# A change to a kernel

A Trainium2 kernel in Tile. Each change is traced through the code before it is run; then its result is given, and at the end why.

## The inputs

From the reference program:

~~~python
D_MODEL = 1024
BATCH = 1
SEQ = 1024
DEPTH = 2
N_MIXERS = 2
N_MLSTM_LAYERS = (DEPTH + 1) // 2
N_CONV_LAYERS = DEPTH // 2
MLSTM_INNER = 2 * D_MODEL
MLSTM_HEADS = 4
MLSTM_HEAD_DIM = MLSTM_INNER // MLSTM_HEADS
QKV_BLOCK = 4
MLSTM_CONV = 4
CHUNK = 64
CONF_KERNEL = 31
D_FF = 2816
FFN_CONV = 3
EPS = 1e-6
kernel_name = "hybrid_mlstm_conformer_convffn_adaln"
_first_inputs = setup_inputs
_narrow_inputs = setup_inputs
~~~

The reference program's inputs, by name, type and shape:

~~~text
x: float32 [1, 1024, 1024]
c: float32 [1, 1024]
ada_w: float32 [2, 1024, 6144]
ada_b: float32 [2, 6144]
norm_mix_g: float32 [2, 1024]
norm_ffn_g: float32 [2, 1024]
final_g: float32 [1024]
mlstm_w_up: float32 [1, 1024, 4096]
mlstm_conv_w: float32 [1, 4, 2048]
mlstm_conv_b: float32 [1, 2048]
mlstm_wq: float32 [1, 512, 4, 4]
mlstm_wk: float32 [1, 512, 4, 4]
mlstm_wv: float32 [1, 512, 4, 4]
mlstm_w_if: float32 [1, 6144, 8]
mlstm_b_if: float32 [1, 8]
mlstm_ln_w: float32 [1, 2048]
mlstm_skip: float32 [1, 2048]
mlstm_w_down: float32 [1, 2048, 1024]
conf_w_pw1: float32 [1, 1024, 2048]
conf_b_pw1: float32 [1, 2048]
conf_dw_w: float32 [1, 31, 1024]
conf_dw_b: float32 [1, 1024]
conf_ln_g: float32 [1, 1024]
conf_ln_b: float32 [1, 1024]
conf_w_pw2: float32 [1, 1024, 1024]
conf_b_pw2: float32 [1, 1024]
ffn_w_up: float32 [2, 1024, 5632]
ffn_conv_w: float32 [2, 3, 5632]
ffn_conv_b: float32 [2, 5632]
ffn_w_down: float32 [2, 2816, 1024]
~~~

## The kernel

This version passes the check below. Parts that the changes do not touch are left out, as marked.

~~~python
from contextlib import ExitStack
from itertools import chain
import concourse.bass as bass
import concourse.tile as tile
from concourse import mybir
from concourse._compat import with_exitstack
F32 = mybir.dt.float32
F32R = mybir.dt.float32r
AF = mybir.ActivationFunctionType
ALU = mybir.AluOpType
PSUM = bass.MemoryType.PSUM
DRAM = bass.MemoryType.DRAM
P = 128
D = 1024
S = 1024
DEPTH = 2
KB = D // P
HS = 512
NHALF = S // HS
INNER = 2048
IB = INNER // P
HEADS = 4
CB = IB // HEADS
DH = INNER // HEADS
NJ = S // P
FF = 2816
FB = FF // P
MK = 4
CK = 31
FK = 3
EPS = 1e-6
BIG = 1.0e30
GUARD_MAX = 1.0e17
PAR = {}
# ... lines 35 to 58 left out
NPAR = _n
CON = {}
# ... lines 61 to 64 left out
NCON = _n
ON_PE = (1, 3, 5, 7)
@with_exitstack
def trunk(ctx, tc, a):
    nc = tc.nc
    v, sc, gp, pe = nc.vector, nc.scalar, nc.gpsimd, nc.tensor
    dma = nc.sync.dma_start
    main = ctx.enter_context(tc.tile_pool(name="main", bufs=1))
    hpool = ctx.enter_context(tc.tile_pool(name="hpool", bufs=16))
    wpool = ctx.enter_context(tc.tile_pool(name="wpool", bufs=3))
    tpool = ctx.enter_context(tc.tile_pool(name="tpool", bufs=4))
    psum = ctx.enter_context(tc.tile_pool(name="psum", bufs=8, space=PSUM))
    dpool = ctx.enter_context(tc.tile_pool(name="dpool", bufs=1, space=DRAM))
    def phase(name, bufs=1, side=None):
        return tc.tile_pool(name=name, bufs=bufs, side=side, reuse_waits="tile")
    uid = [0]
    def nm(s):
        uid[0] += 1
        return f"{s}_{uid[0]}"
    def ps(shape=(P, HS)):
        return psum.tile(list(shape), F32, tag="ps", name=nm("ps"), padded_shape=[P, HS])
    def t512(dt=F32, tag="t512"):
        return tpool.tile([P, HS], dt, tag=tag, name=nm(tag))
    par = main.tile([P, NPAR], F32, name="par")
    dma(par, a["par"])
    con = main.tile([P, NCON], F32, name="con")
    dma(con, a["con"])
    def pv(name, *idx):
        o, w = PAR[name]
        i = 0
        dims = {
            "ada_b": (DEPTH, 48),
            "gmix": (DEPTH, KB),
            "gffn": (DEPTH, KB),
            "mcw": (MK, IB),
            "fcw": (DEPTH, FK, 2 * FB),
            "fcb": (DEPTH, 2 * FB),
            "dww": (CK, KB),
        }.get(name, (w,))
        for n, k in zip(dims, idx):
            i = i * n + k
        left = 1
        for n in dims[len(idx):]:
            left *= n
            i *= n
        return par[:, o + i : o + i + left]
    def cv(name):
        o, w = CON[name]
        return con[:, o : o + w]
    ones = main.tile([P, P], F32, name="ones")
    gp.memset(ones, 1.0)
    epst = main.tile([P, 1], F32, name="epst")
    gp.memset(epst, EPS)
    ident = cv("ident")
    x_ = []
    mod = main.tile([P, DEPTH, 48], F32, name="mod")
    sclA = main.tile([P, DEPTH, 2, KB], F32, name="sclA")
    ada_ = []
    def raw_tile():
        return wpool.tile([P, 1024], F32, tag="raw", name=nm("raw"))
    def ada_block(layer, b):
        crep, pool = ada_
        w = pool.tile([P, D], F32, tag="ada", name=nm("ada"), bufs=3)
        dma(w, a["ada"][layer, b])
        v.scalar_tensor_tensor(w, w, 1.0, crep, ALU.mult, ALU.mult, accum_out=mod[:, layer, b : b + 1])
        v.tensor_tensor(mod[:, layer, b : b + 1], mod[:, layer, b : b + 1], pv("ada_b", layer, b), ALU.add)
    def scale_of(layer, which, k0, k1):
        g = pv("gmix" if which == 0 else "gffn", layer)
        b = 24 * which + 8
        v.scalar_tensor_tensor(
            sclA[:, layer, which, k0:k1], mod[:, layer, b + k0 : b + k1], 1.0, g[:, k0:k1], ALU.add, ALU.mult
        )
    def ada_part(layer, part):
        for k in range(KB):
            ada_block(layer, 8 * part + k)
        if part in (1, 4):
            scale_of(layer, part // 3, 0, KB)
    def split(raw, out_hi, out_lo):
        sc.copy(out_hi, raw)
        v.tensor_tensor(out_lo, raw, out_hi.bitcast(F32), ALU.subtract)
    def load_weight(src, tag="wu", pool=wpool, bufs=3):
        r = raw_tile()
        dma(r, src)
        w = pool.tile([P, 2, 1024], F32R, tag=tag, name=nm(tag), bufs=bufs)
        split(r, w[:, 0], w[:, 1])
        return w
    PASS = ((0, 0), (0, 1), (1, 0))
    def proj_k(o, w, acts, k, nk):
        for n, (i, j) in enumerate(PASS):
            pe.matmul(
                o,
                w[:, i, k * P : (k + 1) * P],
                acts[k][:, j, :],
                start=k == 0 and n == 0,
                stop=k == nk - 1 and n == 2,
            )
    def proj(w, acts):
        o = ps()
        for k in range(len(acts)):
            proj_k(o, w, acts, k, len(acts))
        return o
    def rms_scale(x, h, on_pe=False):
        c0 = h * HS
        o = ps()
        if on_pe:
            for k in range(KB):
                s = t512()
                sc.activation(s, x[:, k, c0 : c0 + HS], AF.Square)
                pe.matmul(o, ones, s, start=k == 0, stop=k == KB - 1)
        else:
            acc = t512()
            sc.activation(acc, x[:, 0, c0 : c0 + HS], AF.Square)
            for k in range(1, KB):
                s = t512()
                sc.activation(s, x[:, k, c0 : c0 + HS], AF.Square)
                v.tensor_tensor(acc, acc, s, ALU.add)
            pe.matmul(o, ones, acc, start=True, stop=True)
        r = t512()
        sc.activation(r, o, AF.Sqrt, scale=1.0 / D, bias=epst)
        v.reciprocal(r, r)
        return r
    def htile():
        return hpool.tile([P, 2, HS], F32R, tag="h", name=nm("h"))
    class Norm:
        def __init__(self, x, layer, which, first=None):
            self.args = x, layer, which, first
            self.acts = [None] * NHALF
        def half(self, h):
            if self.acts[h] is not None:
                return self.acts[h]
            x, layer, which, first = self.args
            self.acts[h] = [htile() for _ in range(KB)]
            c0 = h * HS
            r = rms_scale(x, h, on_pe=first is not None)
            for k in range(KB):
                if first is not None and h == 0:
                    first(k)
                A = sclA[:, layer, which, k : k + 1]
                sh = mod[:, layer, 24 * which + k : 24 * which + k + 1]
                t = t512()
                v.scalar_tensor_tensor(t, x[:, k, c0 : c0 + HS], A, r, ALU.mult, ALU.mult)
                hl = self.acts[h][k]
                sc.activation(hl[:, 0], t, AF.Identity, bias=sh)
                v.scalar_tensor_tensor(hl[:, 1], t, sh, hl[:, 0].bitcast(F32), ALU.add, ALU.subtract)
            return self.acts[h]
    def up_stream(srcs, half, lead=3, ws=()):
        ws = dict(enumerate(ws))
        def load(i):
            if i < len(srcs) and i not in ws:
                ws[i] = load_weight(srcs[i])
        for i in range(lead):
            load(i)
        got = []
        for h in range(NHALF):
            acts = half(h)
            os = [ps() for _ in range(lead)]
            for k in range(KB):
                for i in range(lead):
                    proj_k(os[i], ws[i], acts, k, KB)
            got += [(i, h, o) for i, o in enumerate(os)]
        yield from got
        for i in range(lead, len(srcs)):
            load(i)
            load(i + 1)
            for h in range(NHALF):
                yield i, h, proj(ws[i], half(h))
    def conv_tile(pool, nk):
        u = pool.tile([P, nk - 1 + S], F32, tag="u", name=nm("u"), bufs=3)
        gp.memset(u[:, : nk - 1], 0.0)
        return u
    def causal_conv(pool, u, o, h, taps, bias, nk, bufs):
        c0 = h * HS
        sc.copy(u[:, nk - 1 + c0 : nk - 1 + c0 + HS], o)
        c = pool.tile([P, HS], F32, tag="c", name=nm("c"), bufs=bufs)
        sc.activation(c, o, AF.Identity, scale=taps[nk - 1], bias=bias)
        for i in range(nk - 2, -1, -1):
            v.scalar_tensor_tensor(c, u[:, i + c0 : i + c0 + HS], taps[i], c, ALU.mult, ALU.add)
        return c
    def residual(o, gate, m, c0):
        xs = x_[0][:, m, c0 : c0 + HS]
        v.scalar_tensor_tensor(xs, o, gate, xs, ALU.mult, ALU.add)
    def down_one(ws, ins, layer, part, m, h):
        o = ps()
        n, last = 0, 3 * len(ws) - 1
        for w, p in zip(ws, ins):
            for i, j in PASS:
                pe.matmul(o, w[:, i, m * P : (m + 1) * P], p[:, j, :], start=n == 0, stop=n == last)
                n += 1
        residual(o, mod[:, layer, 8 * part + m : 8 * part + m + 1], m, h * HS)
    def down_half(ws, ins, layer, part, h):
        for m in range(KB):
            down_one(ws, ins, layer, part, m, h)
    def ffn(layer, normed, following):
        with phase(nm("ffn"), 2) as fp:
            u, c, p = {}, {}, {}
            carry = fp.tile([P, 4, FK - 1], F32, name=nm("carry"), bufs=1)
            def conv_half(b, h, o):
                taps = [pv("fcw", layer, t, b) for t in range(FK)]
                c[b, h] = causal_conv(fp, u[b], o, h, taps, pv("fcb", layer, b), FK, 4)
                j = b % FB
                if (j, h) in c and (FB + j, h) in c:
                    g, val = c.pop((j, h)), c.pop((FB + j, h))
                    sc.activation(g, g, AF.Silu)
                    v.tensor_tensor(val, g, val, ALU.mult)
                    p[j, h] = fp.tile([P, 2, HS], F32R, tag="p", name=nm("p"), bufs=6)
                    split(val, p[j, h][:, 0], p[j, h][:, 1])
            def downs(js):
                return [load_weight(a["fdown"][layer, j], "wd", fp, 2) for j in js]
            def flush(j):
                ws = downs((j, j + 1))
                for m in range(KB):
                    for h in range(NHALF):
                        down_one(ws, [p[j, h], p[j + 1, h]], layer, 5, m, h)
            order = [b for j in range(FB) for b in (j, FB + j)]
            cut = 2 * (FB - 2)
            for i, h, o in up_stream([a["fup"][layer, b] for b in order[:cut]], normed.half):
                b = order[i]
                if h == 0:
                    u[b] = conv_tile(fp, FK)
                conv_half(b, h, o)
                if h == NHALF - 1 and b >= FB and b % 2 == FB % 2 and b > FB:
                    flush(b - FB - 2)
            tail = (FB - 4, FB - 2)
            for h in range(NHALF):
                for i, b in enumerate(order[cut:]):
                    o = proj(load_weight(a["fup"][layer, b]), normed.half(h))
                    if h and i == 0:
                        following()
                    u[b] = conv_tile(fp, FK)
                    edge = u[b][:, HS : HS + FK - 1]
                    if h:
                        gp.tensor_copy(edge, carry[:, i])
                    conv_half(b, h, o)
                    if not h:
                        gp.tensor_copy(carry[:, i], edge)
                for j in tail:
                    down_half(downs((j, j + 1)), [p[j, h], p[j + 1, h]], layer, 5, h)
    def mlstm(normed, keep, k1, es1, es_x0):
        xc_d = [dpool.tile([P, S], F32, name=f"xc_d{j}") for j in range(IB)]
        sz_d = [dpool.tile([P, S], F32, name=f"sz_d{j}") for j in range(IB)]
        hn_d = [dpool.tile([P, S], F32, name=f"hn_d{j}") for j in range(IB)]
        v_d = [dpool.tile([NJ, P, DH], F32, name=f"v_d{h}") for h in range(HEADS)]
        rows_d = dpool.tile([2, HEADS, S], F32, name="rows_d")
        if True:
            m4 = keep.tile([P, 2, IB, 4], F32, name="m4")
            biases = keep.tile([P, HEADS, NJ, NJ], F32, name="biases")
            vmean = keep.tile([P, HEADS, NJ], F32, name="vmean")
            mask4 = cv("mask4")
            g2 = k1.tile([P, IB, 9], F32, name="g2")
            g1r = k1.tile([P, 2, IB, 8], F32R, name="g1r")
            gst = [k1.tile([P, P], F32R, name=f"gst{i}") for i in range(2)]
            for g in gst:
                gp.memset(g.bitcast(F32), 0.0)
            grow = k1.tile([16, S], F32, name="grow")
            gtok = k1.tile([P, NJ, 8], F32, name="gtok")
            stream = up_stream([a["mup"][j] for j in range(2 * IB)], normed.half, 2)
            stream = chain([next(stream)], stream)
            with phase("m0", 1) as mp:
                wxt = mp.tile([P, IB * 4 * 4 + 3 * IB * 8 * 4], F32, name="wxt")
                dma(wxt, a["wx"])
                wkx = wxt[:, : IB * 16].rearrange("p (j i o) -> p j i o", j=IB, i=4)
                wif = [
                    wxt[:, IB * 16 + n * IB * 32 : IB * 16 + (n + 1) * IB * 32].rearrange(
                        "p (j g o) -> p j g o", j=IB, g=8
                    )
# ... lines 330 to 333 left out
                def fold(out, wsmall, wide, n):
                    b = wsmall.rearrange("p j (u o) -> p j u o", u=1).broadcast_to([P, IB, n, 4])
                    v.tensor_tensor(wide, wide, b, ALU.mult)
                    v.tensor_reduce(out, wide, mybir.AxisListType.X, ALU.add)
                wk4 = mp.tile([P, IB, 4], F32, name="wk4", bufs=1)
                dma(wk4, a["wk"])
                g1 = mp.tile([P, IB, 8], F32, name="g1", bufs=1)
                g1k = mp.tile([P, IB, 8], F32, name="g1k", bufs=1)
                mm = mp.tile([P, IB, 4], F32, name="mm", bufs=1)
# ... lines 343 to 347 left out
                fold(mm, wq, wkx, 4)
                v.tensor_scalar(mm, mm, float(DH) ** -0.5, None, ALU.mult)
                m4r = mp.tile([P, 2, IB, 4], F32R, name="m4r", bufs=1)
                split(mm, m4r[:, 0], m4r[:, 1])
                v.tensor_copy(m4, m4r.bitcast(F32))
                split(g1, g1r[:, 0], g1r[:, 1])
            es_x0.close()
            with ExitStack() as es:
                mp = es.enter_context(phase("m1", 2))
                def post(j, u, xc, xr):
                    gs = gst[j % 2]
                    gp.tensor_copy(gs[:, 0:8], g1r[:, 0, j, :].bitcast(F32))
                    gp.tensor_copy(gs[:, 8:16], g1r[:, 1, j, :].bitcast(F32))
                    for h in range(NHALF):
                        sl = slice(h * HS, (h + 1) * HS)
                        og = ps()
                        pe.matmul(og, gs, xr[h][:, 0], start=True, stop=False)
                        pe.matmul(og, gs, xr[h][:, 1], start=False, stop=True)
                        if j == 0:
                            v.tensor_copy(grow[:, sl], og[:16, :])
                        else:
                            v.tensor_tensor(grow[:, sl], og[:16, :], grow[:, sl], ALU.add)
                    bv = mp.tile([P, 137], F32, tag="bv", name=nm("bv"))
                    gp.tensor_tensor(
# ... lines 372 to 377 left out
                    vt = mp.tile([P, NJ, P], F32, tag="vt", name=nm("vt"))
# ... lines 379 to 402 left out
                for i, h, o in stream:
                    if h == 0:
                        us[i] = conv_tile(mp, MK)
                        xcs[i] = mp.tile([P, S], F32, tag="xc", name=nm("xc"))
# ... lines 407 to 411 left out
                    xr = mp.tile([P, 2, HS], F32R, tag="xr", name=nm("xr"), bufs=4)
# ... lines 413 to 421 left out
                def gates():
# ... lines 423 to 435 left out
                    gord = gpool.tile([P, 8, NJ], F32, name="gord", bufs=1)
# ... lines 437 to 442 left out
                    R = HEADS * NJ
                    rt = lambda n, w=P: gpool.tile([R, w], F32, name=n, bufs=1)
# ... lines 445 to 468 left out
                    row = gpool.tile([1, 2, HEADS, NJ], F32, name="grow2", bufs=1)
# ... lines 470 to 474 left out
                    mrow = gpool.tile([1, HEADS, NJ + 1], F32, name="mrow", bufs=1)
# ... lines 476 to 480 left out
                    mpc = gpool.tile([1, HEADS, NJ], F32, name="mpc", bufs=1)
# ... lines 482 to 493 left out
                    v.tensor_scalar(tmp, tmp, GUARD_MAX, None, ALU.min)
                    dma(rows_d[1].rearrange("h (j t) -> (h j) t", t=P), tmp)
                    kt = gpool.tile([1, HEADS, NJ * NJ], F32, name="kt", bufs=1)
                    v.memset(kt, 0.0)
                    for d in range(1, NJ):
                        n = NJ - d
                        step = NJ + 1
                        dst = kt[:, :, d : d + step * (n - 1) + 1 : step]
                        src = kt[:, :, d - 1 : d - 1 + step * (n - 1) + 1 : step]
                        v.tensor_tensor(dst, src, row[:, 0, :, d - 1 : NJ - 1], ALU.add)
                    yield
                    ok = ps()
                    pe.matmul(
                        ok[:, : HEADS * NJ * NJ],
                        ones[:1, :],
                        kt.rearrange("p h n -> p (h n)"),
                        start=True,
                        stop=True,
                    )
                    at = gpool.tile([P, R], F32, name="gat", bufs=1)
                    oa = ps()
                    pe.transpose(oa[:, :R], A, ident[:R, :R])
                    v.tensor_copy(at, oa[:, :R])
                    v.tensor_tensor(
# ... lines 518 to 523 left out
                for i, h, o in stream:
                    j = i - IB
                    if h == 0:
                        sz = gpool.tile([P, S], F32, tag="sz", name=nm("sz"))
                    sc.activation(sz[:, h * HS : (h + 1) * HS], o, AF.Silu)
                    if h == NHALF - 1:
                        dma(sz_d[j], sz)
                        next(gate_steps, None)
                        for b in range(5 * j, 5 * j + 5):
                            ada_block(*((0, 16 + b) if b < 32 else (1, b - 32)))
                scale_of(0, 1, 0, KB)
                scale_of(1, 0, 0, KB)
                scale_of(1, 1, 0, KB)
            es1.close()
            with phase("m2", 2) as mp:
                spilled = (hn_d, xc_d, sz_d)
                early = {}
                def tail(n):
                    early[n, 0] = gated(n, 0, spilled, htile())
                    early[n, 1] = gated(n, 1, spilled, htile())
                finish = attention(mp, xc_d, v_d, hn_d, rows_d, m4, biases, vmean, tail)
                g = [[], []]
                def half(h):
                    for j in range(len(g[h]), KB):
                        if (j, h) not in early:
                            early[j, h] = gated(j, h, spilled, htile())
                        g[h].append(early[j, h])
                    return g[h]
                stream = up_stream([a["mdown"][m] for m in range(KB)], half, 2)
                stream = chain([next(stream)], stream)
                finish()
        return stream, spilled
    def attention(mp, xc_d, v_d, hn_d, rows_d, m4, biases, vmean, tail):
        mask4 = cv("mask4")
        nJ = HS // P
        heads, units = {}, {}
        def load_keys(hd):
            xr, ms = [], []
            for cc in range(CB):
                j = hd * CB + cc
                m = mp.tile([P, 2, P], F32R, tag="ms", name=nm("ms"), bufs=4)
                for i in range(2):
                    gp.tensor_tensor(
                        m[:, i].rearrange("p (n o) -> p n o", o=4),
                        m4[:, i, j : j + 1, :].broadcast_to([P, 32, 4]),
                        mask4.rearrange("p (n u) -> p n u", u=1).broadcast_to([P, 32, 4]),
                        ALU.mult,
                    )
                ms.append(m)
                r = raw_tile()
                dma(r, xc_d[j])
                ts = [htile() for _ in range(NHALF)]
                for h, t in enumerate(ts):
                    split(r[:, h * HS : (h + 1) * HS], t[:, 0], t[:, 1])
                xr.append(ts)
            heads[hd] = [xr, ms, None]
        def load_values(hd):
            vr = []
            for I2 in range(NJ // 2):
                r = raw_tile()
                r3 = r.rearrange("p (i c) -> p i c", i=2)
                dma(r3, v_d[hd][2 * I2 : 2 * I2 + 2].rearrange("i s c -> s i c"))
                pool, tag = ((wpool, "wu"), (mp, "vr"))[I2 % 2]
                t = pool.tile([P, 2, 2, DH], F32R, tag=tag, name=nm("vr"), bufs=3)
                for i in range(2):
                    I = 2 * I2 + i
                    b = vmean[:, hd, I : I + 1]
                    sc.activation(t[:, 0, i], r3[:, i], AF.Identity, bias=b)
                    v.scalar_tensor_tensor(
                        t[:, 1, i], r3[:, i], b, t[:, 0, i].bitcast(F32), ALU.add, ALU.subtract
                    )
                vr.append(t)
            heads[hd][2] = vr
        def queries(hd, hf):
            xr, ms, _ = heads[hd]
            c0 = hf * HS
            mr = mp.tile([P, HS], F32, tag="mr", name=nm("mr"))
            dma(mr, rows_d[0, hd : hd + 1, c0 : c0 + HS].broadcast_to([P, HS]))
            grep = mp.tile([P, HS], F32, tag="grep", name=nm("grep"))
            dma(grep, rows_d[1, hd : hd + 1, c0 : c0 + HS].broadcast_to([P, HS]))
            mdg = mp.tile([P, nJ, P], F32, tag="mdg", name=nm("mdg"))
# ... lines 605 to 611 left out
            for cc in range(CB):
# ... lines 613 to 615 left out
                q = mp.tile([P, 2, HS], F32R, tag="q", name=nm("q"), bufs=6)
# ... lines 617 to 619 left out
        def span(hf, I):
            vlo = max(0, (I - nJ * hf) * P)
            return vlo, min(vlo, HS - 256)
        def scores(hd, hf, I):
# ... lines 624 to 638 left out
            w = mp.tile([P, HS], F32, tag="w", name=nm("w"), bufs=2)
# ... lines 640 to 646 left out
            pt = mp.tile([P, 2, HS], F32R, tag="pt", name=nm("pt"), bufs=3)
# ... lines 648 to 650 left out
            if I == 0:
                un["acc"] = mp.tile([P, HS], F32, tag="acc", name=nm("acc"))
                gp.tensor_copy(un["acc"], w)
# ... lines 654 to 673 left out
        def evacuate(hd, hf):
            un = units[hd, hf]
            sq = un["sq"] = t512()
            un["nsb"] = []
            for cc in range(CB):
                t = mp.tile([P, HS], F32, tag="nsb", name=nm("nsb"), bufs=4)
                sc.copy(t, un["num"][cc])
                un["nsb"].append(t)
                s = sq if cc == 0 else t512()
                sc.activation(s, t, AF.Square)
                if cc:
                    v.tensor_tensor(sq, sq, s, ALU.add)
        def finish(hd, hf):
            un = units.pop((hd, hf))
            od = ps()
            pe.matmul(od, ones, un["acc"], start=True, stop=True)
            ov = ps()
            pe.matmul(ov, ones, un["sq"], start=True, stop=True)
            dg = t512()
            sc.activation(dg, od, AF.Abs)
            v.tensor_tensor(dg, dg, un["grep"], ALU.max)
            sc.activation(dg, dg, AF.Square, scale=EPS ** 0.5)
            v.scalar_tensor_tensor(dg, ov, 1.0 / DH, dg, ALU.mult, ALU.add)
            sc.activation(dg, dg, AF.Sqrt)
            v.reciprocal(dg, dg)
            for cc in range(CB):
                t = un["nsb"][cc]
                v.tensor_tensor(t, t, dg, ALU.mult)
                dma(hn_d[hd * CB + cc][:, hf * HS : (hf + 1) * HS], t)
        items = [(hd, hf, I) for hd in range(HEADS) for hf in range(NHALF) for I in range(nJ * (hf + 1))]
        LAG = 2
# ... lines 705 to 708 left out
        for n in range(len(items) + LAG):
# ... lines 710 to 721 left out
            if n >= LAG:
                hd, hf, I = items[n - LAG]
                values(hd, hf, I)
                if done:
                    finish(*done)
                    done = None
                if I == nJ * (hf + 1) - 1:
                    evacuate(hd, hf)
                    done = (hd, hf)
        return lambda: finish(*done)
    def gated(j, h, spilled, t):
        hn_d, xc_d, sz_d = spilled
        sl = slice(h * HS, (h + 1) * HS)
        r = raw_tile()
        hn, xc = r[:, :HS], r[:, HS:]
        sz = t512()
        dma(hn, hn_d[j][:, sl])
        dma(xc, xc_d[j][:, sl])
        dma(sz, sz_d[j][:, sl])
        sc.activation(xc, xc, AF.Identity, scale=pv("skip", j))
        v.scalar_tensor_tensor(hn, hn, pv("lnw", j), xc, ALU.mult, ALU.add)
        v.tensor_tensor(hn, hn, sz, ALU.mult)
        split(hn, t[:, 0], t[:, 1])
        return t
    def mlstm_down(stream, spilled, following):
        L = 0
        x = x_[0]
        gate = lambda m: mod[:, L, 16 + m : 17 + m]
        for k in range(KB):
            dma(x[:, k, :], a["x"][:, k, :])
        with phase("m3", 15) as mp:
            g = [[], []]
            def gate_next(h):
                t = mp.tile([P, 2, HS], F32R, tag="go", name=nm("go"))
                g[h].append(gated(KB + len(g[h]), h, spilled, t))
            for i, h, o in stream:
                residual(o, gate(i), i, h * HS)
                if h and i:
                    gate_next(0)
            gate_next(0)
            for h in range(NHALF):
                for m in range(KB):
                    o = proj(load_weight(a["mdown"][KB + m]), g[h])
                    if h and m == 1:
                        following()
                    residual(o, gate(m), m, h * HS)
                    if not h:
                        gate_next(1)
    def conformer(normed, es_x, following):
        L = 1
        order = [b for j in range(KB) for b in (j, KB + j)]
        stream = up_stream([a["pw1"][b] for b in order], normed.half, 2)
        stream = chain([next(stream)], stream)
        x_d = dpool.tile([P, KB, S], F32, name="x_d")
        for k in range(KB):
            dma(x_d[:, k, :], x_[0][:, k, :])
        es_x.close()
        es_y = ExitStack()
        yp = es_y.enter_context(phase("cy", side="right"))
        ys = [yp.tile([P, S], F32, name=f"cy{j}") for j in range(KB)]
        gb2 = yp.tile([P, KB], F32, name="gb2")
        v.tensor_tensor(gb2, mod[:, L, 16:24], pv("bpw2"), ALU.mult)
        def natural(j, h):
            y = ys[j][:, h * HS : (h + 1) * HS]
            if j in ON_PE:
                r = HS // 4
                return ys[j].rearrange("p (r n) -> p n r", r=4)[:, h * r : (h + 1) * r, :]
            return y
        def like(j, ap):
            return ap.rearrange("p (n r) -> p n r", r=4) if j in ON_PE else ap
        with phase("conf", 2) as cp:
            n4 = 4 * len(ON_PE)
            w4 = raw_tile()[:, : n4 * 36].rearrange("p (g i) -> p g i", i=36)
            dma(w4, a["w4"])
            dwb4 = cp.tile([P, 64], F32, name="dwb4", bufs=1)
            dma(dwb4, a["dwb4"])
            w4r = cp.tile([P, 2, n4, 36], F32R, name="w4r", bufs=1)
            split(w4, w4r[:, 0], w4r[:, 1])
            mask32 = dwb4[:, 32:64].rearrange("p (u c) -> p u c", u=1)
            pads = []
            for i in range(2):
                t = cp.tile([P, 4, 2, 8 + S // 4], F32R, name=f"u4_{i}", bufs=1)
                gp.memset(t[:, :, :, 0:8].bitcast(F32), 0.0)
                pads.append(t)
            def conv_pe(j, U):
                u4 = pads[ON_PE.index(j) % 2]
                for g in range(4):
                    for r in range(4):
                        dma(
                            u4[32 * r : 32 * r + 32, g, :, 8:].bitcast(F32),
                            U[32 * g : 32 * g + 32, :, r, :].bitcast(F32),
                        )
                return u4
            def conv_pe_group(j, u4, g):
                G = 4 * j + g
                wd = cp.tile([P, 2, 36, 32], F32R, tag="wband", name=nm("wband"))
                for i in range(2):
                    gp.tensor_tensor(
                        wd[:, i],
                        w4r[:, i, 4 * ON_PE.index(j) + g].rearrange("p (d u) -> p d u", u=1).bitcast(F32).broadcast_to([P, 36, 32]),
                        mask32.broadcast_to([P, 36, 32]),
                        ALU.mult,
                    )
                o = ps()
# ... lines 826 to 844 left out
            def conv_dve(j, u, h):
                c0 = h * HS
                y = ys[j][:, c0 : c0 + HS]
                sc.activation(
                    y,
                    u[:, CK - 1 + c0 : CK - 1 + c0 + HS],
                    AF.Identity,
                    scale=pv("dww", CK - 1, j),
                    bias=pv("dwb", j),
                )
                for t in range(CK - 1):
                    v.scalar_tensor_tensor(y, u[:, t + c0 : t + c0 + HS], pv("dww", t, j), y, ALU.mult, ALU.add)
            os, us, later = {}, {}, []
            for i, h, o in stream:
# ... lines 859 to 865 left out
                if j in ON_PE:
                    if h == 0:
                        us[j] = cp.tile([P, 2, 4, S // 4], F32R, tag="cU", name=nm("cU"), bufs=1)
# ... lines 869 to 873 left out
                else:
                    if h == 0:
                        us[j] = cp.tile([P, CK - 1 + S], F32, tag="cu", name=nm("cu"), bufs=3)
# ... lines 877 to 891 left out
        x_[0] = x = xpool.tile([P, KB, S], F32, name="x2")
        for k in range(KB):
            dma(x[:, k, :], x_d[:, k, :])
            v.tensor_scalar(x[:, k, :], x[:, k, :], gb2[:, k : k + 1], None, ALU.add)
        s8 = [[], []]
        def layer_norm(h):
            sl = slice(h * HS, (h + 1) * HS)
            acc = t512()
            v.tensor_copy(like(0, acc), natural(0, h))
            for j in range(1, KB):
                v.tensor_tensor(like(j, acc), natural(j, h), like(j, acc), ALU.add)
            om = ps()
            pe.matmul(om, ones, acc, start=True, stop=True)
            mu = acc
            sc.mul(mu, om, 1.0 / D)
            sq = t512()
            for j in range(KB):
                y = natural(j, h)
                v.tensor_tensor(y, y, like(j, mu), ALU.subtract)
                s = sq if j == 0 else t512()
                sc.activation(like(j, s), y, AF.Square)
                if j:
                    v.tensor_tensor(sq, sq, s, ALU.add)
            yield
            ov = ps()
            pe.matmul(ov, ones, sq, start=True, stop=True)
            r = t512()
            sc.activation(r, ov, AF.Sqrt, scale=1.0 / D, bias=epst)
            v.reciprocal(r, r)
            for j in range(KB):
                y = natural(j, h)
                t = t512()
                v.scalar_tensor_tensor(
                    like(j, t), y, pv("clng")[:, j : j + 1], like(j, r), ALU.mult, ALU.mult
                )
                sc.activation(t, t, AF.Silu, bias=pv("clnb")[:, j : j + 1])
                s8[h].append(htile())
                split(t, s8[h][j][:, 0], s8[h][j][:, 1])
            yield
        for _ in layer_norm(0):
            pass
        second = layer_norm(1)
        for h in range(NHALF):
            for m in range(KB):
                w = load_weight(a["pw2"][m])
                o = proj(w, s8[h])
                if not h and m in (1, 3):
                    next(second)
                if h and m == 1:
                    following()
                residual(o, mod[:, L, 16 + m : 17 + m], m, h * HS)
        es_y.close()
        return x
    def first(k):
        ada_block(0, 8 + k)
        ada_block(0, k)
        scale_of(0, 0, k, k + 1)
    es0, es1 = ExitStack(), ExitStack()
    mkeep = es0.enter_context(phase("mkeep"))
    mk1 = es1.enter_context(phase("mk1"))
    crep = mk1.tile([P, D], F32, name="crep")
    dma(crep, a["crep"])
    sc.activation(crep, crep, AF.Silu)
    ada_.extend((crep, mk1))
    es_x0 = ExitStack()
    xp = es_x0.enter_context(phase("x0"))
    x0 = xp.tile([P, KB, S], F32, name="x0")
    for h in range(NHALF):
        for k in range(KB):
            dma(x0[:, k, h * HS : (h + 1) * HS], a["x"][:, k, h * HS : (h + 1) * HS])
    normed = Norm(x0, 0, 0, first)
    stream, spilled = mlstm(normed, mkeep, mk1, es1, es_x0)
    es0.close()
    es_x = ExitStack()
    xpool = es_x.enter_context(phase("xpool"))
    x = xpool.tile([P, KB, S], F32, name="x")
    x_.append(x)
    n1 = Norm(x, 0, 1)
    mlstm_down(stream, spilled, lambda: n1.half(0))
    n2 = Norm(x, 1, 0)
    ffn(0, n1, lambda: n2.half(0))
    n3 = []
    def begin_ffn():
        n3.append(Norm(x_[0], 1, 1))
        n3[0].half(0)
    x = conformer(n2, es_x, begin_ffn)
    def final(h):
        c0 = h * HS
        r = rms_scale(x, h)
        for k in range(KB):
            xs = x[:, k, c0 : c0 + HS]
            v.scalar_tensor_tensor(xs, xs, pv("gfin")[:, k : k + 1], r, ALU.mult, ALU.mult)
            dma(a["out"][:, k, c0 : c0 + HS], xs)
    ffn(1, n3[0], lambda: final(0))
    final(1)
def layout(inp):
    import numpy as np
    f = {k: np.asarray(t) for k, t in inp.items()}
    def col(t):
        t = t.reshape(-1, t.shape[-1])
        return t.reshape(t.shape[0], -1, P).transpose(2, 0, 1).reshape(P, -1)
    def blocks(w):
        k, m = w.shape
        return w.reshape(k // P, P, m // P, P).transpose(2, 1, 0, 3).reshape(m // P, P, k)
    def small(w):
        return w.reshape(IB, P, 4).transpose(1, 0, 2).reshape(P, IB * 4)
    parts = {
        "ada_b": col(f["ada_b"]),
        "gmix": col(f["norm_mix_g"]),
        "gffn": col(f["norm_ffn_g"]),
        "gfin": col(f["final_g"][None]),
        "mcw": col(f["mlstm_conv_w"][0]),
        "mcb": col(f["mlstm_conv_b"]),
# ... lines 1005 to 1024 left out
    o = CON["mask4"][0]
    con[:, o : o + 32] = np.arange(P)[:, None] // 4 == np.arange(32)[None]
    o = CON["sel16"][0]
    con[:16, o : o + 8] = np.arange(16)[:, None] % 8 == np.arange(8)[None]
    dw = np.zeros((CK + 9, D), np.float32)
    dw[5 : 5 + CK] = f["conf_dw_w"][0]
# ... lines 1031 to 1058 left out
def kernel(**inputs):
# ... lines 1060 to 1064 left out
    aps = {
        k: nc.dram_tensor(f"in_{k}", t.shape, mybir.dt.from_np(t.dtype), kind="ExternalInput").ap()
        for k, t in arrays.items()
    }
    aps["out"] = nc.dram_tensor("out_y", (P, KB, S), F32, kind="ExternalOutput").ap()
# ... lines 1070 to 1075 left out
~~~

## The check

Each version is built for the chip and then run in the instruction-level simulator with its race detector on. The run must end, and the outputs must be finite and agree with the reference within bounds. A version can fail by a data race, a semaphore race, a deadlock, NaN or inf, wrong values, a read of memory that it has not written, or a refusal by the build. The simulator fills memory that was never written with NaN and refuses most reads of bytes that still belong to an earlier tile. Tile gives a tile its slot at its first write; tiles of one tag take their slots in the order in which the code first writes them, while other ready work may be reordered; a deadlock over slots is found when the kernel is built.

## Change 1, to the kernel above

~~~diff
--- before.py
+++ after.py
@@ -163,71 +163,112 @@
         for k in range(len(acts)):
             proj_k(o, w, acts, k, len(acts))
         return o
-    def rms_scale(x, h, on_pe=False):
-        c0 = h * HS
-        o = ps()
-        if on_pe:
-            for k in range(KB):
-                s = t512()
-                sc.activation(s, x[:, k, c0 : c0 + HS], AF.Square)
-                pe.matmul(o, ones, s, start=k == 0, stop=k == KB - 1)
-        else:
-            acc = t512()
-            sc.activation(acc, x[:, 0, c0 : c0 + HS], AF.Square)
-            for k in range(1, KB):
-                s = t512()
-                sc.activation(s, x[:, k, c0 : c0 + HS], AF.Square)
-                v.tensor_tensor(acc, acc, s, ALU.add)
-            pe.matmul(o, ones, acc, start=True, stop=True)
-        r = t512()
-        sc.activation(r, o, AF.Sqrt, scale=1.0 / D, bias=epst)
+    def inverse_rms(total):
+        r = t512()[:, : total.shape[1]]
+        sc.activation(r, total, AF.Sqrt, scale=1.0 / D, bias=epst)
         v.reciprocal(r, r)
         return r
+    def rms_scale(x, c0, n=HS):
+        o = ps()[:, :n]
+        acc = t512()[:, :n]
+        sc.activation(acc, x[:, 0, c0 : c0 + n], AF.Square)
+        for k in range(1, KB):
+            s = t512()[:, :n]
+            sc.activation(s, x[:, k, c0 : c0 + n], AF.Square)
+            v.tensor_tensor(acc, acc, s, ALU.add)
+        pe.matmul(o, ones, acc, start=True, stop=True)
+        return inverse_rms(o)
     def htile():
         return hpool.tile([P, 2, HS], F32R, tag="h", name=nm("h"))
     class Norm:
-        def __init__(self, x, layer, which, first=None):
-            self.args = x, layer, which, first
-            self.acts = [None] * NHALF
-        def half(self, h):
-            if self.acts[h] is not None:
-                return self.acts[h]
-            x, layer, which, first = self.args
-            self.acts[h] = [htile() for _ in range(KB)]
-            c0 = h * HS
-            r = rms_scale(x, h, on_pe=first is not None)
+        def __init__(self, x, layer, which):
+            self.x, self.layer, self.which = x, layer, which
+            self.acts = [[], []]
+            self.r = [None, None]
+        def affine(self, k):
+            layer, which = self.layer, self.which
+            b = 24 * which + k
+            return sclA[:, layer, which, k : k + 1], mod[:, layer, b : b + 1]
+        def stats(self, h):
+            if self.r[h] is None:
+                self.r[h] = rms_scale(self.x, h * HS)
+        def apply(self, h, k):
+            if k < len(self.acts[h]):
+                return
+            A, sh = self.affine(k)
+            t = t512()
+            v.scalar_tensor_tensor(t, self.x[:, k, h * HS : (h + 1) * HS], A, self.r[h], ALU.mult, ALU.mult)
+            hl = htile()
+            sc.activation(hl[:, 0], t, AF.Identity, bias=sh)
+            v.scalar_tensor_tensor(hl[:, 1], t, sh, hl[:, 0].bitcast(F32), ALU.add, ALU.subtract)
+            self.acts[h].append(hl)
+        def prepare(self, h):
+            self.stats(h)
             for k in range(KB):
-                if first is not None and h == 0:
-                    first(k)
-                A = sclA[:, layer, which, k : k + 1]
-                sh = mod[:, layer, 24 * which + k : 24 * which + k + 1]
-                t = t512()
-                v.scalar_tensor_tensor(t, x[:, k, c0 : c0 + HS], A, r, ALU.mult, ALU.mult)
-                hl = self.acts[h][k]
-                sc.activation(hl[:, 0], t, AF.Identity, bias=sh)
-                v.scalar_tensor_tensor(hl[:, 1], t, sh, hl[:, 0].bitcast(F32), ALU.add, ALU.subtract)
-            return self.acts[h]
-    def up_stream(srcs, half, lead=3, ws=()):
+                self.apply(h, k)
+    class FirstNorm(Norm):
+        def stats(self, h):
+            sl = slice(h * HS, (h + 1) * HS)
+            o = ps()
+            for k in range(KB):
+                s = t512()
+                sc.activation(s, self.x[:, k, sl], AF.Square)
+                pe.matmul(o, ones, s, start=k == 0, stop=k == KB - 1)
+            r = inverse_rms(o)
+            for k in range(KB):
+                v.tensor_tensor(self.x[:, k, sl], self.x[:, k, sl], r, ALU.mult)
+        def apply(self, h, k):
+            if h == 0:
+                ada_block(0, 8 + k)
+                ada_block(0, k)
+                scale_of(0, 0, k, k + 1)
+            A, sh = self.affine(k)
+            xs = self.x[:, k, h * HS : (h + 1) * HS]
+            hl = htile()
+            sc.activation(hl[:, 0], xs, AF.Identity, scale=A, bias=sh)
+            sc.activation(xs, xs, AF.Identity, scale=A, bias=sh)
+            (v, gp)[h].tensor_tensor(hl[:, 1], xs, hl[:, 0].bitcast(F32), ALU.subtract)
+            self.acts[h].append(hl)
+    class Ready:
+        def __init__(self, make):
+            self.acts = [[], []]
+            self.make = make
+        def stats(self, h):
+            pass
+        def apply(self, h, k):
+            self.acts[h].append(self.make(h, k))
+    def up_stream(srcs, src, lead=3, both=False, ws=()):
         ws = dict(enumerate(ws))
         def load(i):
             if i < len(srcs) and i not in ws:
                 ws[i] = load_weight(srcs[i])
         for i in range(lead):
             load(i)
-        got = []
+        os = [[ps() for _ in range(lead)] for h in range(NHALF)]
+        def lead_step(h, k):
+            src.apply(h, k)
+            for i in range(lead):
+                proj_k(os[h][i], ws[i], src.acts[h], k, KB)
+        src.stats(0)
+        if both:
+            src.stats(1)
+            for k in range(KB):
+                for h in range(NHALF):
+                    lead_step(h, k)
+        else:
+            for h in range(NHALF):
+                for k in range(KB):
+                    lead_step(h, k)
+                    if (h, k) == (0, 2):
+                        src.stats(1)
         for h in range(NHALF):
-            acts = half(h)
-            os = [ps() for _ in range(lead)]
-            for k in range(KB):
-                for i in range(lead):
-                    proj_k(os[i], ws[i], acts, k, KB)
-            got += [(i, h, o) for i, o in enumerate(os)]
-        yield from got
+            for i in range(lead):
+                yield i, h, os[h][i]
         for i in range(lead, len(srcs)):
             load(i)
             load(i + 1)
             for h in range(NHALF):
-                yield i, h, proj(ws[i], half(h))
+                yield i, h, proj(ws[i], src.acts[h])
     def conv_tile(pool, nk):
         u = pool.tile([P, nk - 1 + S], F32, tag="u", name=nm("u"), bufs=3)
         gp.memset(u[:, : nk - 1], 0.0)
@@ -277,7 +318,7 @@
                         down_one(ws, [p[j, h], p[j + 1, h]], layer, 5, m, h)
             order = [b for j in range(FB) for b in (j, FB + j)]
             cut = 2 * (FB - 2)
-            for i, h, o in up_stream([a["fup"][layer, b] for b in order[:cut]], normed.half):
+            for i, h, o in up_stream([a["fup"][layer, b] for b in order[:cut]], normed):
                 b = order[i]
                 if h == 0:
                     u[b] = conv_tile(fp, FK)
@@ -287,7 +328,7 @@
             tail = (FB - 4, FB - 2)
             for h in range(NHALF):
                 for i, b in enumerate(order[cut:]):
-                    o = proj(load_weight(a["fup"][layer, b]), normed.half(h))
+                    o = proj(load_weight(a["fup"][layer, b]), normed.acts[h])
                     if h and i == 0:
                         following()
                     u[b] = conv_tile(fp, FK)
@@ -299,7 +340,7 @@
                         gp.tensor_copy(carry[:, i], edge)
                 for j in tail:
                     down_half(downs((j, j + 1)), [p[j, h], p[j + 1, h]], layer, 5, h)
-    def mlstm(normed, keep, k1, es1, es_x0):
+    def mlstm(normed, x0, keep, k1, es1, es_x0):
         xc_d = [dpool.tile([P, S], F32, name=f"xc_d{j}") for j in range(IB)]
         sz_d = [dpool.tile([P, S], F32, name=f"sz_d{j}") for j in range(IB)]
         hn_d = [dpool.tile([P, S], F32, name=f"hn_d{j}") for j in range(IB)]
@@ -317,7 +358,11 @@
                 gp.memset(g.bitcast(F32), 0.0)
             grow = k1.tile([16, S], F32, name="grow")
             gtok = k1.tile([P, NJ, 8], F32, name="gtok")
-            stream = up_stream([a["mup"][j] for j in range(2 * IB)], normed.half, 2)
+            lead = 3
+            ws = [load_weight(a["mup"][j]) for j in range(lead)]
+            for k in range(0, KB, 2):
+                dma(x0[:, k : k + 2, HS:], a["x"][:, k : k + 2, HS:])
+            stream = up_stream([a["mup"][j] for j in range(2 * IB)], normed, lead, True, ws)
             stream = chain([next(stream)], stream)
             with phase("m0", 1) as mp:
                 wxt = mp.tile([P, IB * 4 * 4 + 3 * IB * 8 * 4], F32, name="wxt")
@@ -542,14 +587,9 @@
                     early[n, 0] = gated(n, 0, spilled, htile())
                     early[n, 1] = gated(n, 1, spilled, htile())
                 finish = attention(mp, xc_d, v_d, hn_d, rows_d, m4, biases, vmean, tail)
-                g = [[], []]
-                def half(h):
-                    for j in range(len(g[h]), KB):
-                        if (j, h) not in early:
-                            early[j, h] = gated(j, h, spilled, htile())
-                        g[h].append(early[j, h])
-                    return g[h]
-                stream = up_stream([a["mdown"][m] for m in range(KB)], half, 2)
+                def ready(h, k):
+                    return early[k, h] if (k, h) in early else gated(k, h, spilled, htile())
+                stream = up_stream([a["mdown"][m] for m in range(KB)], Ready(ready), 2)
                 stream = chain([next(stream)], stream)
                 finish()
         return stream, spilled
@@ -770,7 +810,7 @@
     def conformer(normed, es_x, following):
         L = 1
         order = [b for j in range(KB) for b in (j, KB + j)]
-        stream = up_stream([a["pw1"][b] for b in order], normed.half, 2)
+        stream = up_stream([a["pw1"][b] for b in order], normed, 2)
         stream = chain([next(stream)], stream)
         x_d = dpool.tile([P, KB, S], F32, name="x_d")
         for k in range(KB):
@@ -942,10 +982,6 @@
                 residual(o, mod[:, L, 16 + m : 17 + m], m, h * HS)
         es_y.close()
         return x
-    def first(k):
-        ada_block(0, 8 + k)
-        ada_block(0, k)
-        scale_of(0, 0, k, k + 1)
     es0, es1 = ExitStack(), ExitStack()
     mkeep = es0.enter_context(phase("mkeep"))
     mk1 = es1.enter_context(phase("mk1"))
@@ -956,28 +992,27 @@
     es_x0 = ExitStack()
     xp = es_x0.enter_context(phase("x0"))
     x0 = xp.tile([P, KB, S], F32, name="x0")
-    for h in range(NHALF):
-        for k in range(KB):
-            dma(x0[:, k, h * HS : (h + 1) * HS], a["x"][:, k, h * HS : (h + 1) * HS])
-    normed = Norm(x0, 0, 0, first)
-    stream, spilled = mlstm(normed, mkeep, mk1, es1, es_x0)
+    for k in range(0, KB, 2):
+        dma(x0[:, k : k + 2, :HS], a["x"][:, k : k + 2, :HS])
+    normed = FirstNorm(x0, 0, 0)
+    stream, spilled = mlstm(normed, x0, mkeep, mk1, es1, es_x0)
     es0.close()
     es_x = ExitStack()
     xpool = es_x.enter_context(phase("xpool"))
     x = xpool.tile([P, KB, S], F32, name="x")
     x_.append(x)
     n1 = Norm(x, 0, 1)
-    mlstm_down(stream, spilled, lambda: n1.half(0))
+    mlstm_down(stream, spilled, lambda: n1.prepare(0))
     n2 = Norm(x, 1, 0)
-    ffn(0, n1, lambda: n2.half(0))
+    ffn(0, n1, lambda: n2.prepare(0))
     n3 = []
     def begin_ffn():
         n3.append(Norm(x_[0], 1, 1))
-        n3[0].half(0)
+        n3[0].prepare(0)
     x = conformer(n2, es_x, begin_ffn)
     def final(h):
         c0 = h * HS
-        r = rms_scale(x, h)
+        r = rms_scale(x, c0)
         for k in range(KB):
             xs = x[:, k, c0 : c0 + HS]
             v.scalar_tensor_tensor(xs, xs, pv("gfin")[:, k : k + 1], r, ALU.mult, ALU.mult)
~~~

### Trace

1. The hunks in order.
 - `rms_scale` takes `c0, n` and `inverse_rms` is split out. It uses tag `ps` and tag `t512` (4 slots).
 - `Norm` is reshaped into `stats`/`apply`/`prepare`. `FirstNorm` scales `x0` in place. `Ready` wraps a maker function. All use tag `h` (16 slots).
 - `up_stream` makes `2*lead` PSUM tiles, interleaves halves when `both`, and calls `stats(1)` after `(0, 2)` otherwise.
 - `ffn` and `conformer` pass the norm object and read `normed.acts[h]`.
 - `mlstm` sets `lead = 3` (it was 2), preloads three weights, then loads the second half of `x0`.
 - The `mdown` stream uses `Ready(ready)`.
 - The trunk tail loads `x0` in pairs and calls `prepare` and `rms_scale(x, c0)`.

2. Are there enough PSUM banks in `up_stream`? With `lead = 3` and `both`, `stats(0)` and `stats(1)` each write one `ps` tile, read by `sc.activation(r, total, AF.Sqrt, ...)`. Then six lead tiles are first written in order (0,0), (0,1), (0,2), (1,0), (1,1), (1,2). That is 2 + 6 = 8 against `bufs=8`. In the non-`both` form three lead tiles are open, the statistic tile makes four, and the remaining three make seven. Each output is one bank, and each group keeps its own bank, so `start=k == 0` clears nothing of another group. The count fits.

3. Does `t512` with 4 slots hold `stats(1)` in the middle of half 0? `r[0]` is held until `apply(0, 7)`. `stats(1)` needs `acc` and a rotating `s`, then `r[1]`; `acc` and `s` are released once the sum and its matmul are done. The `t` of each `apply` ends with `v.scalar_tensor_tensor(hl[:, 1], t, ...)`. Two long holds plus short ones fit in four. If `prepare(0)` already ran, `r[0]` has been released as well.

4. `FirstNorm.apply`: is anything read before it is written? `mod` columns `8+k` and `k` come from `ada_block` when `h == 0`, and `scale_of(0, 0, k, k + 1)` fills `sclA`. With `both`, (0,k) precedes (1,k), so half 1 finds them. `x0` half 1 is loaded by `dma(x0[:, k : k + 2, HS:], ...)` before `up_stream` starts. `hl[:, 0]` is made from `xs` before `xs` is overwritten in place, and the low part is the difference from the same affine. `(v, gp)[h].tensor_tensor` touches only SBUF, which GpSimd may access. All reads of `x0` are traced before the first yield, so `es_x0.close()` follows them.

5. Tags `wu` and `raw`, 3 slots each: three preloaded weights fill `wu`. `load(0..2)` finds them in `ws` and skips. `load(3)` is only reached after all six yields, and every lead matmul is already in the code by then, so `ws[0]` frees. `ffn` ran with lead 3 on the same tags.

6. The consumer of the `mup` stream. `yield i, h, os[h][i]` with `lead = 3` gives (0,0), (1,0), (2,0), (0,1), (1,1), (2,1). Before, with lead 2, the start was (0,0), (1,0), (0,1), (1,1), (2,0). `stream = chain([next(stream)], stream)` keeps that order. How many tiles of each tag stay open across the first three trips?
 - `us[i] = conv_tile(mp, MK)`: tag `u`, `bufs=3`. Three open; fits.
 - `xr = mp.tile([P, 2, HS], F32R, tag="xr", ..., bufs=4)`: (0,0), (1,0), (2,0), (0,1) make four before `post` can take the pair of channel 0. Fits.
 - `xcs[i] = mp.tile([P, S], F32, tag="xc", name=nm("xc"))`: no `bufs`, so the pool's `phase("m1", 2)` gives 2. At (2,0) a third `xc` is opened while `xc` 0 and 1 have only their first halves.

7. Can `xc` 2 wait without blocking itself? Its slot comes from the release of `xc` 0, which needs every access of `xc` 0, the second half at (0,1) included. That half lies in the code after trip (2,0). The lines that fill `xc` and `xr` (407 to 411, 413 to 421) are left out, but an `xc` of width `S` created at `h == 0` in a per-half loop needs trip (0,1) to be complete.

 Might the scheduler run (0,1) early? The PSUM tile `os[1][0]` is ready, and `u` 0 exists. However, `xr` is opened on every trip. `xr` (2,0) precedes `xr` (0,1) in the code, and tiles of one tag are first written in code order. If `xr` (2,0) is split from the `xc` 2 half, it waits for `xc` 2, which waits for the release of `xc` 0, which waits for the split of its second half into `xr` (0,1). That waits for the first write of `xr` (2,0). The cycle closes.

8. Does the cycle depend on an unseen line? Only if `xr` were made from the convolution tile rather than from `xc` could `xr` (2,0) be written without `xc` 2, letting the scheduler slip past. The printed slot counts argue otherwise: lead 2 matched two `xc` slots exactly, and no hunk touches the `xc` line.

9. The second user of this stream, the gate loop, has `sz` with `h == 0` creation. By then trips alternate h within one i (i ≥ 3), so only one is open. The `pw1` stream keeps lead 2, so `conformer` tags see the old order.

10. `Ready`: `ready(h, k)` takes `early[k, h]` when present, otherwise `gated(k, h, ...)`. It reads channels 0 to 7, which heads 0 and 1 wrote, while the pending `finish()` writes head 3. Four lead tiles plus `od` and `ov` make six PSUM tiles. Sixteen `h` tiles are used in total, as many as the tag has.

11. Weighing: numerics, PSUM, weights and norm reads close. The one fault is `lead = 3` against two `xc` slots in `m1`. It does not depend on timing, and a slot cycle is met at build time, before any value is computed. The forecast is a deadlock over the `xc` slots; the remaining doubt is the unseen source of `xr`.

Verdict before the run: it deadlocks (chance of passing: 10 in 100).

### Result

The version deadlocked.

~~~text
DeadlockException: Deadlock detected!
Tile u_102_749 (needed by I-750, InstMemset from kernel.py::274) is waiting for a slot of tag 'u' of pool 'm1' (bufs=3); all of that tag's slots are held by u_65_572, u_69_585, u_73_598.
Tile bv_111_808 (needed by I-809, InstTensorTensor from kernel.py::416) is waiting for a slot of tag 'bv' of pool 'm1' (bufs=2); all of that tag's slots are held by bv_83_643, bv_92_689.
Tile xc_74_600 (needed by I-607, InstActivation from kernel.py::456) is waiting for a slot of tag 'xc' of pool 'm1' (bufs=2); all of that tag's slots are held by xc_66_574, xc_70_587.
Tile wu_134_949 (needed by I-950, InstTensorCopy from kernel.py::143) is waiting for a slot of tag 'wu' of pool 'wpool' (bufs=3); all of that tag's slots are held by wu_100_721, wu_117_835, wu_98_716.
Tile raw_184_1289 (needed by I-1290, InstDMACopy from kernel.py::147) is waiting for a slot of tag 'raw' of pool 'wpool' (bufs=3); all of that tag's slots are held by raw_133_947, raw_150_1061, raw_167_1175.
If the tiles on a line above must be live at the same time, raise bufs= for their tag or give some of them another tag.
  line 1105, in kernel: with tile.TileContext(nc) as tc:
~~~

## Trying a fix

Steps 6 and 7 found it: xc_74 is channel 2's tile, xc_66 and xc_70 are channels 0 and 1. The u, bv, wu and raw lines look like backlog behind it. A repair must complete channels in turn; yielding by channel keeps lead 3 and needs no SBUF.

~~~diff
--- before.py
+++ after.py
@@ -262,7 +262,7 @@
                     if (h, k) == (0, 2):
                         src.stats(1)
-        for h in range(NHALF):
-            for i in range(lead):
-                yield i, h, os[h][i]
+        pairs = [(i, h) for h in range(NHALF) for i in range(lead)]
+        for i, h in sorted(pairs) if both else pairs:
+            yield i, h, os[h][i]
         for i in range(lead, len(srcs)):
             load(i)
~~~

The mup stream now yields (0,0), (0,1), (1,0), (1,1), (2,0), (2,1), the order of its later trips, so two xc slots and four xr slots should serve as they do there. All six sums are finished before the first yield and stay in their own banks. No tile is added, and streams without both keep their order. The remaining risk is a fault that the deadlock hid, such as in the in-place norm, or a left-out line that counts on the old order. Chance of passing: 86 in 100.

The patched version passed the check.

The run confirms that yielding by channel removes the deadlock; the patched version was not run on a chip. The patch cures the fault and keeps `lead = 3` and the interleaved halves. It gives up only the consumer's order of all first halves before any second half. "A repair must complete channels in turn" is too strong: going back to `lead = 2`, which matched the two `xc` slots, is another way round the same count. The reading of the other message lines as backlog is not tested alone.

## Why change 1 failed

The check's text gives the rule: tiles of one tag are first written in code order, and a slot cycle is met at build time. Before the change the stream also yielded by halves, but `lead` was 2, so only two `xc` tiles opened before the first was complete, and `phase("m1", 2)` had a slot for each.

On a chip. The build stops while the instructions are being ordered, so no program exists and nothing reaches a chip.

The trace in hindsight. The forecast was right. Steps 6 and 7 decided it, and their slot count holds.

One statement of step 1 is false. Step 1: "`ffn` and `conformer` pass the norm object and read `normed.acts[h]`"; the `conformer` hunk only passes `normed`, and `ffn` alone reads `normed.acts[h]` there.

Step 7's link from `xc` 2 through `xr` (2,0) to `xr` (0,1) rests on left-out lines, and step 8's answer to that doubt is an argument from slot counts. The message lists no `xr` tile, and the patched version changes the order for every tag at once, so that link stays likely only. The trace named no second fault, and the run showed none.

To carry over. When a change raises the lead of a stream that yields all first halves before any second half, compare the lead with the slots of every tag whose tile the consumer opens at the first half and still needs at the second. For a tag opened on every trip, such as `xr`, count the second-half tile as well.
